# A change to a kernel

A Trainium2 kernel in Tile. Each change is traced through the code before it is run; then its result is given, and at the end why.

## The inputs

From the reference program:

~~~python
D_MODEL = 1024
BATCH = 1
SEQ = 1024
DEPTH = 1
DEC_BATCH = 8
DEC_SEQ = 8
PAST_LEN = 4096
PAGE_SIZE = 128
WINDOW = 128
A_HEADS = 8
A_KV_HEADS = 2
A_HEAD_DIM = 64
A_GROUP = A_HEADS // A_KV_HEADS
B_HEADS = 4
B_KEY_DIM = 128
B_VAL_DIM = 128
CONV_W = 4
DN_CHUNK = 64
CONV_DIM = B_HEADS * (2 * B_KEY_DIM + B_VAL_DIM)
D_FF = 2816
EPS = 1e-6
IN_SIZES = (A_HEADS * A_HEAD_DIM, A_KV_HEADS * A_HEAD_DIM, A_KV_HEADS * A_HEAD_DIM,
            CONV_DIM, B_HEADS * B_VAL_DIM, B_HEADS, B_HEADS, D_MODEL, D_MODEL)
IN_DIM = sum(IN_SIZES)
kernel_name = 'hybrid_swa_sink_gated_deltanet_macaron_step'
_drawn_inputs = setup_inputs
def setup_inputs(seed: int = 0) -> dict:
    key = jax.random.key(seed)
    ks = iter(jax.random.split(key, 32))
    def nrm(shape, scale=1.0):
        return scale * jax.random.normal(next(ks), shape, jnp.float32)
    def gain(n):
        return 1.0 + 0.02 * nrm((DEPTH, n))
    win_buf = min(WINDOW, PAST_LEN)
    dt = jnp.exp(jax.random.uniform(next(ks), (DEPTH, B_HEADS), jnp.float32, math.log(1e-3), math.log(1e-1)))
    return {
        'x_prompt': nrm((BATCH, SEQ, D_MODEL)),
        'x_sample': nrm((DEC_BATCH, DEC_SEQ, D_MODEL)),
        'cache_swa_k': nrm((DEPTH, DEC_BATCH, win_buf, A_KV_HEADS, A_HEAD_DIM)),
        'cache_swa_v': nrm((DEPTH, DEC_BATCH, win_buf, A_KV_HEADS, A_HEAD_DIM)),
        'state_conv': nrm((DEPTH, DEC_BATCH, CONV_W - 1, CONV_DIM)),
        'state_delta': nrm((DEPTH, DEC_BATCH, B_HEADS, B_KEY_DIM, B_VAL_DIM), 0.1),
        'ffn1_norm_pre': gain(D_MODEL),
        'ffn1_norm_post': gain(D_MODEL),
        'ffn1_w_up': nrm((DEPTH, D_MODEL, 2 * D_FF), D_MODEL ** -0.5),
        'ffn1_w_down': nrm((DEPTH, D_FF, D_MODEL), D_FF ** -0.5),
        'mix_norm_pre': gain(D_MODEL),
        'mix_norm_post': gain(D_MODEL),
        'w_in': nrm((DEPTH, D_MODEL, IN_DIM), D_MODEL ** -0.5),
        'attn_sinks': nrm((DEPTH, A_HEADS)),
        'conv_w': nrm((DEPTH, CONV_W, CONV_DIM), CONV_W ** -0.5),
        'dn_a_log': jnp.log(jax.random.uniform(next(ks), (DEPTH, B_HEADS), jnp.float32, 1.0, 16.0)),
        'dn_dt_bias': jnp.log(jnp.expm1(dt)),
        'dn_out_norm': gain(B_VAL_DIM),
        'w_branch_a': nrm((DEPTH, A_HEADS * A_HEAD_DIM, D_MODEL), (A_HEADS * A_HEAD_DIM) ** -0.5),
        'w_branch_b': nrm((DEPTH, B_HEADS * B_VAL_DIM, D_MODEL), (B_HEADS * B_VAL_DIM) ** -0.5),
        'w_out': nrm((DEPTH, D_MODEL, D_MODEL), D_MODEL ** -0.5),
        'ffn2_norm_pre': gain(D_MODEL),
        'ffn2_norm_post': gain(D_MODEL),
        'ffn2_w_up': nrm((DEPTH, D_MODEL, 2 * D_FF), D_MODEL ** -0.5),
        'ffn2_w_down': nrm((DEPTH, D_FF, D_MODEL), D_FF ** -0.5),
    }
def setup_inputs(seed=0):
    import zlib
    import numpy as np
    out = dict(_drawn_inputs(seed))
    spreads = {}
    factors = {'ffn1_norm_pre': 2.728,
     'ffn1_norm_post': 4.062,
     'mix_norm_post': 11.21,
     'attn_sinks': 4.174,
     'dn_out_norm': 12.219,
     'ffn2_norm_pre': 17.789,
     'ffn2_norm_post': 34.79}
    for name, (base, spread) in spreads.items():
        noise = np.random.default_rng([zlib.crc32(name.encode()), seed]).standard_normal(out[name].shape)
        drawn = base * np.exp(spread * noise) if base else spread * noise
        out[name] = __import__('jax').numpy.asarray(drawn.astype(out[name].dtype))
    for name, factor in factors.items():
        out[name] = (out[name] * factor).astype(out[name].dtype)
    return out
~~~

## The kernel

This version passes the check below. Parts that the changes do not touch are left out, as marked.

~~~python
from contextlib import ExitStack
import concourse.bass as bass
import concourse.tile as tile
from concourse import mybir
from concourse._compat import with_exitstack
F32 = mybir.dt.float32
F32R = mybir.dt.float32r
AF = mybir.ActivationFunctionType
ALU = mybir.AluOpType
AX = mybir.AxisListType
P = 128
KT = 8
NPR = 1024
NSM = 64
NT = NPR + NSM
CH = ((0, 384), (384, 768), (768, 1088))
NFF = 22
EPS = 1e-6
NEG = -1.0e30
C_TRI, C_NEG, C_AM, C_OFF = 0, 128, 256, 512
C_TRIS, C_NEGS, C_BONE, C_BLK, C_SMC, C_SMN = 640, 704, 768, 832, 840, 968
C_END = 968 + 128
V_N1A, V_N1B, V_MXA, V_MXB, V_N2A, V_N2B = 0, 8, 16, 24, 32, 40
V_CW, V_SK, V_SKS, V_AL, V_DT, V_DN = 48, 96, 104, 106, 110, 114
V_END = 115
U_K, U_V, U_Q, U_QKV, U_Z, U_GA = 0, 1, 2, 6, 18, 22
@with_exitstack
def body(ctx: ExitStack, tc: tile.TileContext, d):
    nc = tc.nc
    PS = bass.MemoryType.PSUM
    cp = ctx.enter_context(tc.tile_pool(name="cp", bufs=1))
    wp = ctx.enter_context(tc.tile_pool(name="wp", bufs=4))
    tp = ctx.enter_context(tc.tile_pool(name="tp", bufs=3))
    pp = ctx.enter_context(tc.tile_pool(name="pp", bufs=3, space=PS))
    dp = ctx.enter_context(tc.tile_pool(name="dp", bufs=1, space=bass.MemoryType.DRAM))
    xp = [ctx.enter_context(tc.tile_pool(name="xp", bufs=2))] * 3
    eye1 = cp.tile([P, 2 * P], F32, tag="eye1", name="eye1")
    vec = cp.tile([P, V_END], F32, tag="vec", name="vec")
    nc.sync.dma_start(vec, d["vec"])
    ident = eye1[:, 0:P]
    ones = eye1[:, P : 2 * P]
    xd = [dp.tile([P, KT, b - a], F32, tag=f"xd{c}", name=f"xd{c}") for c, (a, b) in enumerate(CH)]
    oad = dp.tile([4, P, NT], F32, tag="oad", name="oad")
    obd = dp.tile([4, P, NT], F32, tag="obd", name="obd")
    zd = dp.tile([4, P, NT], F32, tag="zd", name="zd")
    bd = [dp.tile([34, 32, 32], F32, tag=f"bd{i}", name=f"bd{i}") for i in range(12)]
    gd = dp.tile([16, P, NT], F32, tag="gd", name="gd")
    def half(pool, tag, dt, c, name):
        return pool[c].tile([P, 4, CH[c][1] - CH[c][0]], dt, tag=f"{tag}{c}", name=name, bufs=2)
    def whole(pool, tag, dt, c, name):
        return [half(pool, tag, dt, c, f"{name}{c}_{j}") for j in range(2)]
    def at(t, k):
        return t[k // 4][:, k % 4, :]
    def pairs(pool, name):
        return [(whole(pool, "A", F32R, c, f"{name}h"), whole(pool, "B", F32R, c, f"{name}l")) for c in range(3)]
    cnt = [0]
    def uid(s):
        cnt[0] += 1
        return f"{s}_{cnt[0]}"
    def t1():
        return tp.tile([P, 400], F32, tag="T1", name=uid("t1"), bufs=4)
    def t2():
        return tp.tile([P, 384], F32, tag="T2", name=uid("t2"), bufs=2)
    def t3():
        return s2b.tile([P, 384], F32, tag="T3", name=uid("t3"), bufs=2)
    def pa():
        return pp.tile([P, 512], F32, tag="pa", name=uid("pa"))
    def ph():
        return pp.tile([P, 512], F32, tag="ph", name=uid("ph"), bufs=2)
    def py():
        return pp.tile([P, 512], F32, tag="py", name=uid("py"), bufs=2)
    turn = [0]
    def pb():
        turn[0] += 1
        return (ph, py)[turn[0] % 2]()
    def load_w(src, name, parts=1, each=None):
        raw = wp.tile([P, KT, P], F32, tag="raw", name=f"r_{name}", bufs=2)
        hi = wp.tile([P, KT, P], F32R, tag="wh", name=f"h_{name}")
        lo = wp.tile([P, KT, P], F32R, tag="wl", name=f"l_{name}")
        w = KT // parts
        for i in range(parts):
            s = slice(i * w, i * w + w)
            nc.sync.dma_start(raw[:, s, :], src[:, s, :])
            if each:
                each(i)
            nc.scalar.copy(hi[:, s, :], raw[:, s, :])
            nc.vector.tensor_tensor(out=lo[:, s, :], in0=raw[:, s, :], in1=hi[:, s, :].bitcast(F32), op=ALU.subtract)
        return hi, lo
    def gemm(ps, w, xs, c, ks=range(KT), wk=None):
        hi, lo = w
        xh, xl = xs[c]
        n = CH[c][1] - CH[c][0]
        ks = list(ks)
        for i, k in enumerate(ks):
            j = k if wk is None else wk[i]
            first, last = i == 0, i == len(ks) - 1
            nc.tensor.matmul(ps[:, :n], hi[:, j, :], at(xh, k), start=first, stop=False)
            nc.tensor.matmul(ps[:, :n], hi[:, j, :], at(xl, k), start=False, stop=False)
            nc.tensor.matmul(ps[:, :n], lo[:, j, :], at(xh, k), start=False, stop=last)
    def newton(dst, ve, tmp):
        nc.scalar.activation(tmp, dst, AF.Square)
        nc.vector.tensor_tensor(out=tmp, in0=tmp, in1=ve, op=ALU.mult)
        nc.vector.tensor_scalar(out=tmp, in0=tmp, scalar1=-0.5, scalar2=1.5, op0=ALU.mult, op1=ALU.add)
        nc.vector.tensor_tensor(out=dst, in0=dst, in1=tmp, op=ALU.mult)
    epsc = cp.tile([P, 1], F32, tag="epsc", name="epsc")
    nc.vector.memset(epsc, EPS)
    seed = cp.tile([P, 1], F32, tag="seed", name="seed")
    nc.scalar.activation(seed, epsc, AF.Abs_reciprocal_sqrt)
    def po_tile():
        return pp.tile([P, 512], F32, tag="po", name=uid("po"), bufs=1)
    def rtemp(pool, tag, bufs):
        return pool.tile([P, 384], F32, tag=tag, name=uid(tag), bufs=bufs)
    def rms(pool, src, n, dst, scale, nk, urgent=True):
        acc = rtemp(pool, "P1", 2)
        nc.scalar.activation(acc[:, :n], src(0), AF.Square)
        for k in range(1, nk):
            sq = rtemp(pool, "P2", 4)
            if not urgent and k % 2:
                nc.gpsimd.tensor_tensor(out=sq[:, :n], in0=src(k), in1=src(k), op=ALU.mult)
            else:
                nc.scalar.activation(sq[:, :n], src(k), AF.Square)
            nc.vector.tensor_tensor(out=acc[:, :n], in0=acc[:, :n], in1=sq[:, :n], op=ALU.add)
        ps = po_tile()
        with tc.high_priority(offset=4000 if urgent else 0):
            nc.tensor.matmul(ps[:, :n], ones, acc[:, :n], start=True, stop=True)
        tmp = rtemp(pool, "P2", 4)
        nc.scalar.activation(dst, ps[:, :n], AF.Abs_reciprocal_sqrt, scale=scale, bias=epsc)
        nc.vector.tensor_scalar(out=acc[:, :n], in0=ps[:, :n], scalar1=scale, scalar2=EPS, op0=ALU.mult, op1=ALU.add)
        newton(dst, acc[:, :n], tmp[:, :n])
    def split(src, hi, lo):
        nc.scalar.copy(hi, src)
        nc.vector.tensor_tensor(out=lo, in0=src, in1=hi.bitcast(F32), op=ALU.subtract)
    def make_xn(x, xs, wcol, c):
        xh, xl = xs[c]
        for k in range(KT):
            wv = vec[:, wcol + k : wcol + k + 1]
            nc.scalar.activation(at(xh, k), at(x, k), AF.Copy, scale=wv)
            nc.vector.scalar_tensor_tensor(
                out=at(xl, k), in0=at(x, k), scalar=wv, in1=at(xh, k).bitcast(F32), op0=ALU.mult, op1=ALU.subtract
            )
    def post_x(pool, name):
        return [whole(pool, "B", F32, c, name) for c in range(3)]
    def post(pool, ys, gain, xr, xsrc, out=None):
        for c, (a, b) in enumerate(CH):
            n = b - a
            y = ys[c]
            for j in range(2):
                nc.sync.dma_start(xr[c][j], xsrc[c][:, 4 * j : 4 * j + 4, :])
            ry = rtemp(pool, "ry", 2)
            rms(pool, lambda k: at(y, k), n, ry[:, :n], 1.0 / 1024.0, KT)
            for k in range(KT):
                nc.vector.scalar_tensor_tensor(
                    out=at(y, k), in0=at(y, k), scalar=gain[:, k : k + 1], in1=ry[:, :n], op0=ALU.mult, op1=ALU.mult
                )
                eng = nc.vector if out and c == 2 and k % 2 else nc.gpsimd
                eng.tensor_tensor(out=at(y, k), in0=at(y, k), in1=at(xr[c], k), op=ALU.add)
                if out and k % 2:
                    nc.sync.dma_start(out[c][:, k - 1 : k + 1, :], y[k // 4][:, k % 4 - 1 : k % 4 + 1, :])
            yield c
    def spill(y, dst):
        for j in range(2):
            nc.sync.dma_start(dst[:, 4 * j : 4 * j + 4, :], y[j])
    def ffn(up, down, xs, r, pool, tagname, first=None, ahead=None, tail=2):
        y = [whole(pool, "A", F32, c, f"y{tagname}") for c in range(3)]
        G = 2
        NG = NFF // G
        def updo(hh, hl, wg, wu, c, warm=False):
            a, b = CH[c]
            n = b - a
            pg, pu = pa(), pa()
            gemm(pg, wg, xs, c)
            gemm(pu, wu, xs, c)
            s = t1()
            u = t2()
            nc.vector.tensor_tensor(out=s[:, :n], in0=pg[:, :n], in1=r[c], op=ALU.mult)
            nc.scalar.activation(s[:, :n], s[:, :n], AF.Silu)
            if warm:
                nc.scalar.activation(seed, s[:, 0:1], AF.Abs_reciprocal_sqrt, scale=0.0, bias=epsc)
            nc.vector.tensor_tensor(out=u[:, :n], in0=pu[:, :n], in1=r[c], op=ALU.mult)
            nc.vector.tensor_tensor(out=s[:, :n], in0=s[:, :n], in1=u[:, :n], op=ALU.mult)
            nc.scalar.copy(hh, s[:, :n])
            nc.vector.tensor_tensor(out=hl, in0=s[:, :n], in1=hh.bitcast(F32), op=ALU.subtract)
        def downdo(g, hs, wd, c):
            a, b = CH[c]
            n = b - a
            for k in range(KT):
                ps = pb()
                for i in range(G):
                    hi, lo = wd[i]
                    hh, hl = hs[i]
                    nc.tensor.matmul(ps[:, :n], hi[:, k, :], hh, start=i == 0, stop=False)
                    nc.tensor.matmul(ps[:, :n], hi[:, k, :], hl, start=False, stop=False)
                    nc.tensor.matmul(ps[:, :n], lo[:, k, :], hh, start=False, stop=i == G - 1)
                if g == 0:
                    nc.scalar.copy(at(y[c], k), ps[:, :n])
                else:
                    nc.vector.tensor_tensor(out=at(y[c], k), in0=ps[:, :n], in1=at(y[c], k), op=ALU.add)
        def ldu(f, which):
            return load_w(up[which * NFF + f], uid(f"u{tagname}"))
        def ldd(f):
            return load_w(down[f].rearrange("p (k m) -> p k m", m=P), uid(f"d{tagname}"))
        def hq(h, i):
            return h[:, 2 * i, :], h[:, 2 * i + 1, :]
        for g in range(NG - tail):
            fs = [g * G + i for i in range(G)]
            h = [half(pool, "B", F32R, c, f"h{tagname}{g}_{c}") for c in range(3)]
            if g == 0:
                ws = first() if first else [(ldu(f, 0), ldu(f, 1)) for f in fs]
                for c in range(3):
                    for i in range(G):
                        updo(*hq(h[c], i), *ws[i], c)
                        if i == 0 and first:
# ... lines 213 to 229 left out
    wabr = cp.tile([P, KT, 8], F32, tag="wabr", name="wabr")
    wab = cp.tile([P, KT, 16], F32R, tag="wab", name="wab")
    hv1 = cp.tile([P, KT], F32, tag="hv1", name="hv1")
    hv2 = cp.tile([P, KT], F32, tag="hv2", name="hv2")
    nc.vector.tensor_scalar_mul(hv1, vec[:, V_N1B : V_N1B + KT], 0.5)
    nc.vector.tensor_scalar_mul(hv2, vec[:, V_N2B : V_N2B + KT], 0.5)
    def rtile(name):
        return [cp.tile([P, b - a], F32, tag=f"r{c}", name=f"{name}{c}") for c, (a, b) in enumerate(CH)]
    xn1 = pairs(xp, "xa")
    r1 = rtile("r1")
    def region(name, bufs):
        return (
            tc.tile_pool(name=f"{name}a", bufs=bufs, side="left", reuse_waits="tile"),
            tc.tile_pool(name=f"{name}b", bufs=bufs, side="right", reuse_waits="tile"),
        )
    g1 = region("s1", 2)
    with g1[0] as s1a, g1[1] as pt:
        s1 = [s1a, s1a, pt]
        x0 = [whole(s1, "A", F32, c, "x0") for c in range(3)]
        def load_x(c, k):
            nc.sync.dma_start(x0[c][k // 4][:, k % 4 : k % 4 + 2, :], d[f"x{c}"][:, k : k + 2, :])
        def ahead(c):
            if c < 3:
                if c > 0:
                    make_xn(x0[c], xn1, V_N1A, c)
                rms(pt, lambda k: at(x0[c], k), CH[c][1] - CH[c][0], r1[c], 1.0 / 1024.0, KT, urgent=False)
        def first():
# ... lines 257 to 260 left out
            make_xn(x0[0], xn1, V_N1A, 0)
            with tc.high_priority(offset=500):
                ahead(0)
            w1 = [(wg, wu), (load_w(d["up1"][1], "wg1"), load_w(d["up1"][NFF + 1], "wu1"))]
# ... lines 265 to 269 left out
        def unit(u, name):
            return load_w(win[u], name)
        nc.sync.dma_start(wabr, d["wab"])
        nc.scalar.copy(wab[:, :, 0:8], wabr)
        nc.vector.tensor_tensor(out=wab[:, :, 8:16], in0=wabr, in1=wab[:, :, 0:8].bitcast(F32), op=ALU.subtract)
        y1, xr1 = ffn(d["up1"], d["dn1"], xn1, r1, s1, "a", first=first, ahead=ahead)
        wk = unit(U_K, "k")
# ... lines 277 to 285 left out
    SL = [(s2a if k < 11 else s2b).tile([P, NT], F32, tag=f"s{k}", name=f"s{k}") for k in range(16)]
    cst = s2b.tile([P, C_END], F32, tag="cst", name="cst")
    nc.sync.dma_start(cst, d["cst"])
    YA = SL[2:6] + SL[0:2] + SL[6:8]
    HA = SL[8:16]
    atok = cp.tile([P, 9, 8], F32, tag="atok", name="atok")
    nc.vector.memset(atok, 0.0)
    kT, vT = YA[4], YA[5]
    qs = cp.tile([P, 8, 4, 8], F32, tag="qs", name="qs")
    def do_ab(c):
# ... lines 296 to 303 left out
        ab = t1()
        with tc.high_priority(offset=20000):
            nc.vector.tensor_tensor(out=ab[:16, :n], in0=ps[:16, :n], in1=r2[c][:16, :], op=ALU.mult)
        pst = pb()
# ... lines 308 to 314 left out
    def do_kv(dst, w, c):
        a, b = CH[c]
        ps = pa()
        gemm(ps, w, xn2, c)
        with tc.high_priority(offset=20000):
            nc.vector.tensor_tensor(out=dst[:, a:b], in0=ps[:, : b - a], in1=r2[c], op=ALU.mult)
    def do_q(t, w, c):
# ... lines 322 to 324 left out
        e = min(b, NPR)
        with tc.high_priority(offset=20000):
            nc.vector.scalar_tensor_tensor(
                out=YA[t][:, a:e], in0=ps[:, : e - a], scalar=0.125, in1=r2[c][:, : e - a], op0=ALU.mult, op1=ALU.mult
            )
        if b > NPR:
# ... lines 331 to 335 left out
    hvd = cp.tile([P, 1], F32, tag="hvd", name="hvd")
# ... lines 337 to 353 left out
    for nm, w in (("a", 36), ("x", 36), ("e", 36), ("u", 36), ("w", 36), ("z", 36), ("g", 36), ("beta", 36), ("bh", 36), ("gc", 36), ("gl", 36), ("kds", 36), ("bg", 36), ("gtot", 32), ("gts", 32), ("nea", 4)):
        tk[nm] = s2b.tile([P, w], F32, tag=f"tk_{nm}", name=f"tk_{nm}")
    def v94(t):
        return t.rearrange("p (c h) -> p c h", h=4)
# ... lines 358 to 397 left out
    nc.scalar.activation(tk["gts"], psg[:, 128:160], AF.Exp)
    nc.vector.tensor_tensor(out=tk["kds"], in0=tk["gl"], in1=tk["gc"], op=ALU.subtract)
    nc.scalar.activation(tk["kds"], tk["kds"], AF.Exp)
    nc.scalar.activation(tk["gtot"], tk["gl"][:, 0:32], AF.Exp)
    nc.scalar.activation(tk["bg"], tk["gc"], AF.Exp)
    nc.vector.tensor_tensor(out=tk["bg"], in0=tk["bg"], in1=tk["beta"], op=ALU.mult)
    vtok = YA[6]
    vts = cp.tile([NSM, P], F32, tag="vts", name="vts")
    for hlf in range(2):
        ps = py()
        for j in range(4):
            n = hlf * 4 + j
            nc.tensor.transpose(ps[:, j * P : (j + 1) * P], vT[:, n * P : (n + 1) * P], ident)
        nc.scalar.copy(vtok[:, hlf * 512 : hlf * 512 + 512], ps)
    ps = py()
    nc.tensor.transpose(ps[:NSM, :P], vT[:, NPR:NT], ident)
    nc.scalar.copy(vts, ps[:NSM, :P])
    for b in range(8):
        nc.sync.dma_start(d["vso"][b, 120:128, :], vts[b * 8 : b * 8 + 8, :])
    def st():
        return cp.tile([P, 16], F32, tag="st", name=uid("st"), bufs=4)
    sbr = YA[7][:, :1024].rearrange("p (i c) -> p i c", c=512)
    ptr = YA[5][:, :1024].rearrange("p (i c) -> p i c", c=512)
    def softmax(s3, sk, sm, j):
        w = s3.shape[2]
        nc.vector.tensor_reduce(out=sm[:, 0:j], in_=s3, op=ALU.max, axis=AX.X)
        nc.vector.tensor_tensor(out=sm[:, 0:j], in0=sm[:, 0:j], in1=sk, op=ALU.max)
        nc.vector.tensor_tensor(out=sm[:, 4 : 4 + j], in0=sk, in1=sm[:, 0:j], op=ALU.subtract)
        nc.vector.tensor_scalar_mul(sm[:, 2 : 2 + j], sm[:, 0:j], -1.0)
        nc.scalar.activation(sm[:, 4 : 4 + j], sm[:, 4 : 4 + j], AF.Exp)
# ... lines 428 to 435 left out
    def att_s(it):
        n, g2, tp2 = items[it]
        lo, hi = 64 * g2, 64 * g2 + 64
        k0 = 128 if n == 0 else 0
        ps = py()
        for j in range(2):
            nc.tensor.matmul(
                ps[:, j * 256 + k0 : j * 256 + 256],
                YA[tp2 * 2 + j][lo:hi, n * P : n * P + P],
                kT[lo:hi, (n - 1) * P + k0 : (n + 1) * P],
                start=True,
                stop=True,
# ... lines 448 to 457 left out
    def att_o(it):
        n, g2, tp2 = items[it]
        lo, hi = 64 * g2, 64 * g2 + 64
        sb = sbr[:, it % 2, :]
        if n not in pos:
            pos[n] = po_tile()
        po = pos[n]
        pt = py()
        h2s = (1,) if n == 0 else (0, 1)
        for h2 in h2s:
# ... lines 468 to 471 left out
        ptb = ptr[:, it % 2, :]
        nc.scalar.copy(ptb[:, h2s[0] * 256 : 512], pt[:, h2s[0] * 256 : 512])
        for h2 in h2s:
            blk = n - 1 + h2
            nc.tensor.matmul(
                po[lo:hi, tp2 * 256 : tp2 * 256 + 256],
                vtok[:, blk * P + lo : blk * P + hi],
                ptb[:, h2 * 256 : h2 * 256 + 256],
                start=h2 == h2s[0],
                stop=h2 == 1,
            )
        if g2 == 1 and tp2 == 1:
            for t in range(4):
                nc.scalar.copy(YA[t][:, n * P : n * P + P], po[:, t * P : t * P + P])
    def attention_prompt():
        for it in range(len(items)):
            att_s(it)
            if it > 0:
                att_o(it - 1)
        att_o(len(items) - 1)
        for t in range(4):
            nc.sync.dma_start(oad[t, :, :NPR], YA[t][:, :NPR])
    def attention_sample():
        kc, vc = YA[5], YA[7]
        nc.sync.dma_start(vc[:, :NPR].rearrange("p (b c) -> p b c", c=P), d["vc"].rearrange("b k c -> k b c"))
        nc.sync.dma_start(kc[:, :NPR].rearrange("p (b c) -> p b c", c=P), d["kc"])
        pos = po_tile()
        for it in range(4):
            bg2, g2 = it // 2, it % 2
            lo, hi = 64 * g2, 64 * g2 + 64
            ps = py()
            for b4 in range(4):
                b = bg2 * 4 + b4
                ql = qs[lo:hi, b, :, :].rearrange("p t k -> p (t k)")
                nc.tensor.matmul(ps[32 * b4 : 32 * b4 + 32, 0:128], ql, kc[lo:hi, b * P : b * P + P], start=True, stop=True)
                nc.tensor.matmul(ps[32 * b4 : 32 * b4 + 32, 128:192], ql, kT[lo:hi, NPR:NT], start=True, stop=True)
            sb = YA[6][:, it * 256 : it * 256 + 192]
            nc.vector.tensor_tensor(out=sb[:, 0:128], in0=ps[:, 0:128], in1=cst[:, C_SMC : C_SMC + P], op=ALU.add)
            nc.vector.tensor_tensor(
                out=sb[:, 128:192], in0=ps[:, 128:192], in1=cst[:, C_SMN + bg2 * NSM : C_SMN + bg2 * NSM + NSM], op=ALU.add
            )
            softmax(sb.unsqueeze(1), vec[:, V_SKS + g2 : V_SKS + g2 + 1], st(), 1)
            pt = py()
            nc.tensor.transpose(pt[:, 0:128], sb[:, 0:128], ident)
            nc.tensor.transpose(pt[:NSM, 128:256], sb[:, 128:192], ident)
            ptb = YA[0][:, it * 256 : it * 256 + 256]
            nc.scalar.copy(ptb[:, 0:128], pt[:, 0:128])
            nc.scalar.copy(ptb[:NSM, 128:256], pt[:NSM, 128:256])
            nc.tensor.matmul(
                pos[lo:hi, bg2 * 128 : bg2 * 128 + 128], vts[:, lo:hi], ptb[:NSM, 128:256], start=True, stop=False
            )
            for b4 in range(4):
                b = bg2 * 4 + b4
                nc.tensor.matmul(
                    pos[lo:hi, bg2 * 128 + 32 * b4 : bg2 * 128 + 32 * b4 + 32],
                    vc[:, b * P + lo : b * P + hi],
                    ptb[:, 32 * b4 : 32 * b4 + 32],
                    start=False,
                    stop=b4 == 3,
                )
        obs = YA[1][:, :256]
        nc.vector.tensor_copy(
            obs.rearrange("p (t b k) -> p t b k", t=4, b=8), pos[:, :256].rearrange("p (b t k) -> p t b k", t=4, b=8)
        )
        nc.sync.dma_start(oad[:, :, NPR:NT].rearrange("t p q -> p t q"), obs.rearrange("p (t q) -> p t q", t=4))
    ncv = cp.tile([P, 12, 3], F32, tag="ncv", name="ncv")
    nc.vector.memset(ncv, 0.0)
    def conv_unit(u, dst):
        w = unit(U_QKV + u, f"qkv{u}")
        cw = [vec[:, V_CW + u * 4 + j : V_CW + u * 4 + j + 1] for j in range(4)]
        for c, (a, b) in enumerate(CH):
# ... lines 543 to 547 left out
            pre = t1()
            with tc.high_priority(offset=20000):
                nc.vector.tensor_tensor(out=pre[:, 3 : 3 + m], in0=ps[:, :m], in1=r2[c][:, :m], op=ALU.mult)
            nc.vector.tensor_copy(pre[:, 0:3], ncv[:, u, 0:3])
# ... lines 552 to 559 left out
            if c == 2:
                pres = pre[:, 300:388].rearrange("p (b t) -> p b t", t=11)
                sc = cp.tile([P, 24], F32, tag="sc", name=uid("sc"), bufs=2)
                nc.sync.dma_start(sc, d["scv"][:, u, :])
                sn = cp.tile([P, 27], F32, tag="sn", name=uid("sn"), bufs=2)
# ... lines 565 to 584 left out
    def colsum_rsqrt(src, sq, ve, rr, tmp, scale, ps):
        nc.scalar.activation(sq, src, AF.Square)
        for a, b in ((0, 512), (512, 1024), (1024, NT)):
            pq = ps()
            nc.tensor.matmul(pq[:, : b - a], ones, sq[:, a:b], start=True, stop=True)
            nc.scalar.activation(ve[:, a:b], pq[:, : b - a], AF.Identity, scale=scale, bias=epsc)
        nc.scalar.activation(rr, ve, AF.Abs_reciprocal_sqrt)
        newton(rr, ve, tmp)
    def l2(x, A, l2s, ps):
        colsum_rsqrt(x, A[4], A[3], A[5], A[6], 0.25, ps)
        nc.vector.scalar_tensor_tensor(out=x, in0=x, scalar=0.5 * l2s, in1=A[5], op0=ALU.mult, op1=ALU.mult)
    def z_unit(h):
        w = unit(U_Z + h, f"z{h}")
        for c, (a, b) in enumerate(CH):
            n = b - a
            ps = pa()
            gemm(ps, w, xn2, c)
            z = t1()
            with tc.high_priority(offset=20000):
                nc.vector.tensor_tensor(out=z[:, :n], in0=ps[:, :n], in1=r2[c], op=ALU.mult)
            sg = t3()
            nc.scalar.activation(sg[:, :n], z[:, :n], AF.Tanh, scale=0.5)
            nc.vector.scalar_tensor_tensor(out=z[:, :n], in0=sg[:, :n], scalar=1.0, in1=z[:, :n], op0=ALU.add, op1=ALU.mult)
            nc.sync.dma_start(zd[h, :, a:b], z[:, :n])
    def gate_do(i, w, c):
        a, b = CH[c]
        n = b - a
        ps = pa()
        gemm(ps, w, xn2, c)
        z = t1()
        with tc.high_priority(offset=20000):
            nc.vector.tensor_tensor(out=z[:, :n], in0=ps[:, :n], in1=r2[c], op=ALU.mult)
            nc.scalar.activation(z[:, :n], z[:, :n], AF.Tanh, scale=0.5)
        nc.sync.dma_start(gd[i, :, a:b], z[:, :n])
    def gate_unit(i):
        w = unit(U_GA + i, f"ga{i}")
        for c in range(3):
            gate_do(i, w, c)
    def delta_head(h, A, ps):
        q, k, v, M, L, U, QK, R = A
        ar = R[:, :NPR].rearrange("p (i c) -> p i c", c=P)
        mq = s2b.tile([P, 2 * NSM], F32, tag="mq", name=f"mq{h}", bufs=2)
        def tile_of(c):
            w = P if c < 8 else NSM
            return w, slice(c * P, c * P + w), c * 4 + h
        l2(q, A, P ** -0.5, ps)
        l2(k, A, 1.0, ps)
        def wide(t, c0):
            return t[:, c0 * P : c0 * P + 512]
        D, E = R[:, 0:512], R[:, 512:1024]
        for c0 in (0, 4):
# ... lines 636 to 643 left out
            for i in range(4):
                w, cs, ix = tile_of(c0 + i)
                nc.vector.scalar_tensor_tensor(
# ... lines 647 to 649 left out
                    in1=cst[:, C_NEG : C_NEG + P],
                    op0=ALU.subtract,
                    op1=ALU.add,
                )
# ... lines 654 to 660 left out
            for i in range(4):
                w, cs, ix = tile_of(c0 + i)
                nc.tensor.matmul(pk[:, i * P : i * P + P], k[:, cs], k[:, cs], start=True, stop=True)
            nc.scalar.copy(D, pt)
            for i in range(4):
                w, cs, ix = tile_of(c0 + i)
# ... lines 667 to 674 left out
        for c in range(8, 9):
# ... lines 676 to 682 left out
            nc.vector.scalar_tensor_tensor(
                out=Ds, in0=p[:w, 0:w], scalar=tk["gc"][:w, ix : ix + 1], in1=neg, op0=ALU.subtract, op1=ALU.add
            )
            nc.scalar.activation(Ds, Ds, AF.Exp)
# ... lines 687 to 691 left out
            DT = ar[:w, 6, :w]
            nc.scalar.copy(DT, p[:w, 384 : 384 + w])
            nc.vector.scalar_tensor_tensor(
                out=M[:w, cs], in0=p[:w, 128 : 128 + w], scalar=tk["beta"][:w, ix : ix + 1], in1=DT, op0=ALU.mult, op1=ALU.mult
# ... lines 696 to 709 left out
        for c0 in (0, 4):
            for t in (k, v):
                p = ps()
                for i in range(4):
                    nc.tensor.transpose(p[:, i * P : i * P + P], t[:, (c0 + i) * P : (c0 + i + 1) * P], ident)
                nc.scalar.copy(wide(t, c0), p)
        nc.vector.memset(Ld, 0.0)
        nc.vector.memset(U[:34, 0:1024:33], 1.0)
        for j in range(31):
# ... lines 719 to 725 left out
            )
            nc.vector.tensor_tensor(out=Ld[:, j + 1 :, 0 : j + 1], in0=Ld[:, j + 1 :, 0 : j + 1], in1=tv, op=ALU.subtract)
        nc.sync.dma_start(bl, Ld)
        Ut = Md
# ... lines 730 to 733 left out
        for b in range(4):
            bs = slice(32 * b, 32 * b + 32)
            nc.sync.dma_start(L3[bs, :, bs], bl[8 * b : 8 * b + 8].rearrange("c r s -> r c s"))
            nc.sync.dma_start(U3[bs, :, bs], bu[8 * b : 8 * b + 8].rearrange("c r s -> r c s"))
        for b in range(2):
            nc.sync.dma_start(U[32 * b : 32 * b + 32, NPR + 32 * b : NPR + 32 * b + 32], bu[32 + b])
        def scale_u(c, Ub):
            w, cs, ix = tile_of(c)
            nc.vector.tensor_scalar_mul(Ub, U[:w, cs], tk["bg"][:w, ix : ix + 1])
            nc.scalar.mul(U[:w, cs], U[:w, cs], tk["bh"][:w, ix : ix + 1])
        for c0 in (0, 4):
            X = D
            Xh = X[:64, :].rearrange("p (i c) -> p i c", c=P)[:, :, 0:64]
            cl = [(c0 + i) * P for i in range(4)]
            p1 = ps()
            for i, a in enumerate(cl):
                nc.tensor.matmul(p1[:, i * P : i * P + P], M[:, a : a + P], U[:, a : a + P], start=True, stop=True)
            nc.scalar.copy(X, p1)
            p2, p3 = ps(), ps()
            for i, a in enumerate(cl):
                nc.tensor.matmul(p2[:, i * P : i * P + P], L[:, a : a + P], X[:, i * P : i * P + P], start=True, stop=True)
            for i, a in enumerate(cl):
                nc.tensor.matmul(p3[:, i * P : i * P + P], X[:, i * P : i * P + P], L[:, a : a + P], start=True, stop=True)
            nc.vector.tensor_tensor(out=wide(U, c0), in0=wide(U, c0), in1=p2, op=ALU.subtract)
            nc.vector.tensor_tensor(out=wide(L, c0), in0=wide(L, c0), in1=p3, op=ALU.subtract)
            p4 = ps()
            for i, a in enumerate(cl):
                nc.tensor.matmul(
                    p4[:64, i * 64 : i * 64 + 64], M[64:128, a : a + 64], U[64:128, a + 64 : a + P], start=True, stop=True
                )
            nc.scalar.copy(Xh, p4[:64, 0:256].rearrange("p (i c) -> p i c", c=64))
            for i, a in enumerate(cl):
                nc.tensor.matmul(
                    p4[:64, 256 + i * 64 : 320 + i * 64], L[0:64, a : a + 64], X[:64, i * P : i * P + 64], start=True, stop=True
                )
            nc.scalar.mul(U3[0:64, c0 : c0 + 4, 64:128], p4[:64, 256:512].rearrange("p (i c) -> p i c", c=64), -1.0)
            for i in range(4):
                scale_u(c0 + i, E[:, i * P : i * P + P])
            p5 = ps()
            for i, a in enumerate(cl):
                nc.tensor.matmul(p5[:, i * P : i * P + P], k[:, a : a + P], E[:, i * P : i * P + P], start=True, stop=True)
            nc.scalar.mul(wide(M, c0), p5, -1.0)
        w, cs, ix = tile_of(8)
        p = ps()
        nc.tensor.transpose(p[:w, 0:128], k[:, cs], ident)
        nc.tensor.transpose(p[:w, 128:256], v[:, cs], ident)
        nc.scalar.copy(ar[:w, 6:8, :], p[:w, 0:256].rearrange("p (i c) -> p i c", c=P))
        Ub = ar[:w, 5, :w]
        scale_u(8, Ub)
        p5 = ps()
        nc.tensor.matmul(p5[:, :w], ar[:w, 6, :], Ub, start=True, stop=True)
        nc.scalar.mul(mq[:, :NSM], p5[:, :w], -1.0)
        S0 = L[:, :NPR].rearrange("p (b e) -> p b e", e=P)
        nc.sync.dma_start(S0, d["sd"][:, h].rearrange("b p e -> p b e"))
        S = None
        for c in range(8):
            w, cs, ix = tile_of(c)
            p = ps()
            nc.tensor.matmul(p[:, 0:128], U[:, cs], v[:, cs], start=True, stop=c == 0)
            if c > 0:
                nc.tensor.matmul(p[:, 0:128], M[:, cs], S, start=False, stop=True)
            vns = ar[:, c % 2, :]
            nc.vector.tensor_scalar_mul(vns, p[:, 0:128], tk["kds"][:, ix : ix + 1])
            vn = ar[:, 2 + c % 2, :]
            nc.scalar.copy(vn, p[:, 0:128])
            nc.tensor.matmul(p[:, 128:256], k[:, cs], vns, start=True, stop=True)
            S2 = ar[:, 4 + c % 2, :]
            if c > 0:
                nc.vector.scalar_tensor_tensor(
                    out=S2, in0=S, scalar=tk["gtot"][:, ix : ix + 1], in1=p[:, 128:256], op0=ALU.mult, op1=ALU.add
                )
            else:
                nc.vector.tensor_copy(S2, p[:, 128:256])
            po = ps()
            if c > 0:
                nc.tensor.matmul(po[:, 0:128], S, q[:, cs], start=True, stop=False)
            nc.tensor.matmul(po[:, 0:128], vn, QK[:, cs], start=c == 0, stop=True)
            nc.scalar.copy(QK[:, cs], po[:, 0:128])
            S = S2
        nc.sync.dma_start(d["dpo"][h], S)
        ss = slice(NPR, NT)
        ix = 32 + h
        p = ps()
        pv = p[:, 0:128].rearrange("p (g b t) -> p b g t", g=2, t=8)
        mqv = mq.rearrange("p (g b t) -> p b g t", g=2, t=8)
        for b in range(8):
            nc.tensor.matmul(pv[:, b], S0[:, b, :], mqv[:, b], start=b == 0, stop=False)
        nc.tensor.matmul(p[:, 0:64], ar[:NSM, 7, :], U[:NSM, ss], start=False, stop=True)
        vnT = ar[:, 0, 0:64]
        nc.scalar.copy(ar[:, 0, :], p[:, 0:128])
        po = ps()
        nc.tensor.transpose(po[:NSM, 0:128], vnT, ident)
        vn, vns = ar[:NSM, 1, :], ar[:NSM, 2, :]
        nc.scalar.copy(vn, po[:NSM, 0:128])
        nc.vector.tensor_scalar_mul(vns, po[:NSM, 0:128], tk["kds"][:NSM, ix : ix + 1])
        nc.tensor.matmul(po[:, 128:192], vn, QK[:NSM, ss], start=True, stop=True)
        nc.vector.tensor_tensor(out=QK[:, ss], in0=po[:, 128:192], in1=ar[:, 0, 64:128], op=ALU.add)
        nc.gpsimd.tensor_tensor(
            out=S0, in0=S0, in1=tk["gts"][:, 8 * h : 8 * h + 8].unsqueeze(2).to_broadcast([P, 8, P]), op=ALU.mult
        )
        for hf in range(2):
            vm = k[:NSM, 512 * hf : 512 * hf + 512]
            nc.vector.tensor_tensor(
                out=vm.rearrange("p (b e) -> p b e", e=P),
                in0=vns.unsqueeze(1).to_broadcast([NSM, 4, P]),
                in1=cst[:NSM, C_BLK + 4 * hf : C_BLK + 4 * hf + 4].unsqueeze(2).to_broadcast([NSM, 4, P]),
                op=ALU.mult,
            )
            p6 = ps()
            nc.tensor.matmul(p6, ar[:NSM, 6, :], vm, start=True, stop=True)
            nc.vector.tensor_tensor(
                out=L[:, 512 * hf : 512 * hf + 512], in0=L[:, 512 * hf : 512 * hf + 512], in1=p6, op=ALU.add
            )
        nc.sync.dma_start(d["dso"][:, h].rearrange("b p e -> p b e"), S0)
        nc.sync.dma_start(U, zd[h])
        colsum_rsqrt(QK, q, k, v, M, 1.0 / P, ps)
        nc.vector.scalar_tensor_tensor(out=QK, in0=QK, scalar=hvd, in1=v, op0=ALU.mult, op1=ALU.mult)
        nc.gpsimd.tensor_tensor(out=QK, in0=QK, in1=U, op=ALU.mult)
        nc.sync.dma_start(obd[h], QK)
    def conv_head(h, A):
        for j in range(3):
            conv_unit(4 * j + h, A[j])
    attention_prompt()
    attention_sample()
    conv_head(0, HA)
    z_unit(0)
    delta_head(0, HA, ph)
    z_unit(1)
    conv_head(1, YA)
    delta_head(1, YA, py)
    z_unit(2)
    z_unit(3)
    for i in range(0, 2):
        gate_unit(i)
    conv_head(2, HA)
    delta_head(2, HA, ph)
    for i in range(2, 5):
        gate_unit(i)
    conv_head(3, YA)
    delta_head(3, YA, py)
    for i in range(5, 12):
        gate_unit(i)
    wg4 = [unit(U_GA + i, f"ga{i}") for i in range(12, 16)]
    for c in range(3):
        for i in range(4):
            gate_do(12 + i, wg4[i], c)
    g2[1].__exit__(None, None, None)
    g2[0].__exit__(None, None, None)
    g3 = region("s3", 2)
    s3a, pt = ctx.enter_context(g3[0]), ctx.enter_context(g3[1])
    s3 = [s3a, s3a, pt]
    oab = pairs(xp, "oab")
    m = pairs(s3, "m")
    for c, (a, b) in enumerate(CH):
        n = b - a
        for t in range(8):
            o = rtemp(pt, "P2", 4)
            nc.sync.dma_start(o[:, :n], (oad if t < 4 else obd)[t % 4, :, a:b])
            split(o[:, :n], at(oab[c][0], t), at(oab[c][1], t))
    def br(dd, w, c):
        a, b = CH[c]
        n = b - a
        pA, pB = pa(), pa()
        gemm(pA, w, oab, c, ks=range(0, 4))
        gemm(pB, w, oab, c, ks=range(4, 8))
        ga, gb = t1(), t2()
        nc.sync.dma_start(ga[:, :n], gd[dd, :, a:b])
        nc.sync.dma_start(gb[:, :n], gd[8 + dd, :, a:b])
        nc.vector.scalar_tensor_tensor(out=ga[:, :n], in0=ga[:, :n], scalar=1.0, in1=pA[:, :n], op0=ALU.add, op1=ALU.mult)
        nc.vector.scalar_tensor_tensor(out=gb[:, :n], in0=gb[:, :n], scalar=1.0, in1=pB[:, :n], op0=ALU.add, op1=ALU.mult)
        nc.vector.tensor_tensor(out=ga[:, :n], in0=ga[:, :n], in1=gb[:, :n], op=ALU.add)
        mh, ml = at(m[c][0], dd), at(m[c][1], dd)
        nc.scalar.mul(mh, ga[:, :n], 0.5)
        nc.vector.scalar_tensor_tensor(
            out=ml, in0=ga[:, :n], scalar=0.5, in1=mh.bitcast(F32), op0=ALU.mult, op1=ALU.subtract
        )
    for q4 in range(2):
        ws = [load_w(d["wbr"][q4 * 4 + i], f"br{q4 * 4 + i}") for i in range(4)]
        for c in range(3):
            for i in range(4):
                br(q4 * 4 + i, ws[i], c)
    y2 = [whole(xp, "A", F32, c, "y2") for c in range(3)]
    xr2 = post_x(xp, "xr2")
    for q4 in range(2):
        ws = [load_w(d["wo"][q4 * 4 + i], f"wo{q4 * 4 + i}") for i in range(4)]
        for c, (a, b) in enumerate(CH):
            for i in range(4):
                ps = pa()
                gemm(ps, ws[i], m, c)
                with tc.high_priority(offset=20000):
                    nc.scalar.copy(at(y2[c], q4 * 4 + i), ps[:, : b - a])
    xn3 = pairs(s3, "xc")
    r3 = rtile("r3")
    for c in post(pt, y2, vec[:, V_MXB : V_MXB + KT], xr2, xd):
        a, b = CH[c]
        make_xn(y2[c], xn3, V_N2A, c)
        rms(pt, lambda k: at(y2[c], k), b - a, r3[c], 1.0 / 1024.0, KT)
        spill(y2[c], xd[c])
    y3, xr3 = ffn(d["up2"], d["dn2"], xn3, r3, xp, "b")
    for c in post(pt, y3, hv2, xr3, xd, [d[f"yo{c}"] for c in range(3)]):
        pass
def _consts():
    import numpy as np
    c = np.zeros((P, C_END), np.float32)
    i = np.arange(P)
    neg = np.float32(NEG)
    tri = i[None, :] >= i[:, None]
    c[:, C_TRI : C_TRI + P] = tri
    c[:, C_NEG : C_NEG + P] = np.where(tri, np.float32(0), neg)
    c[:, C_AM : C_AM + P] = np.where(i[None, :] > i[:, None], np.float32(0), neg)
    c[:, C_AM + P : C_AM + 2 * P] = np.where(i[None, :] <= i[:, None], np.float32(0), neg)
    c[:, C_OFF : C_OFF + P] = (i[None, :] // 32) != (i[:, None] // 32)
    s = np.arange(NSM)
    same = (s[None, :] // 8) == (s[:, None] // 8)
    ts = same & (s[None, :] >= s[:, None])
    c[:NSM, C_TRIS : C_TRIS + NSM] = ts
    c[:NSM, C_NEGS : C_NEGS + NSM] = np.where(ts, np.float32(0), neg)
    c[:NSM, C_BONE : C_BONE + NSM] = same
    c[:NSM, C_BLK : C_BLK + 8] = (s[:, None] // 8) == np.arange(8)[None, :]
    c[:, C_SMC : C_SMC + P] = np.where(i[None, :] > (i[:, None] % 8), np.float32(0), neg)
    for bg in range(2):
        o = C_SMN + bg * NSM
        ok = ((s[None, :] // 8) == (bg * 4 + i[:, None] // 32)) & ((s[None, :] % 8) <= (i[:, None] % 8))
        c[:, o : o + NSM] = np.where(ok, np.float32(0), neg)
    return c
def kernel(**inputs):
    import numpy as np
    import concourse.bacc as _bacc
    import concourse.tile as _tile
    from concourse.bass_utils import run_bass_kernel_spmd as _run
    I = {k: np.asarray(v) for k, v in inputs.items()}
    L0 = lambda k: I[k][0]
    def feat(v):
        return v.reshape(-1, P).T
    def units(w):
        k = w.shape[0] // P
        return np.ascontiguousarray(w.reshape(k, P, -1, P).transpose(2, 1, 0, 3))
    arr = {}
    x = np.concatenate([I["x_prompt"].reshape(NPR, 1024), I["x_sample"].reshape(NSM, 1024)], 0)
    xt = np.ascontiguousarray(x.T).reshape(KT, P, NT).transpose(1, 0, 2)
    for c, (a, b) in enumerate(CH):
        arr[f"x{c}"] = np.ascontiguousarray(xt[:, :, a:b])
    arr["cst"] = _consts()
    arr["eye1"] = np.concatenate([np.eye(P, dtype=np.float32), np.ones((P, P), np.float32)], 1)
    sinks = L0("attn_sinks")
    rep = lambda v: np.broadcast_to(v[None, :], (P, v.shape[0]))
    pidx = np.arange(P)
    cols = [feat(L0(n)) for n in ("ffn1_norm_pre", "ffn1_norm_post", "mix_norm_pre", "mix_norm_post", "ffn2_norm_pre", "ffn2_norm_post")]
    cols.append(L0("conv_w").reshape(4, 12, P).transpose(2, 1, 0).reshape(P, 48))
    cols.append(rep(sinks))
    cols.append(np.stack([sinks[4 * g + (pidx // 8) % 4] for g in range(2)], 1))
    cols += [rep(L0("dn_a_log")), rep(L0("dn_dt_bias")), feat(L0("dn_out_norm"))]
    arr["vec"] = np.ascontiguousarray(np.concatenate(cols, 1))
    for n, a in (("1", "ffn1"), ("2", "ffn2")):
        arr["up" + n] = units(L0(a + "_w_up")).reshape(2 * NFF, P, KT, P)
        arr["dn" + n] = np.ascontiguousarray(L0(a + "_w_down")).reshape(NFF, P, 1024)
    w = L0("w_in")
    perm = np.concatenate([np.concatenate([np.arange(64 * t, 64 * t + 64), np.arange(64 * (t + 4), 64 * (t + 4) + 64)]) for t in range(4)])
    arr["wab"] = np.ascontiguousarray(w[:, 2816:2824].reshape(KT, P, 8).transpose(1, 0, 2))
    win = np.concatenate([w[:, 512:768], w[:, perm], w[:, 768:2816], w[:, 2824:]], 1)
    arr["win"] = units(win)
    wbr = np.concatenate([L0("w_branch_a")[perm], L0("w_branch_b")], 0)
    arr["wbr"] = units(wbr)
    arr["wo"] = units(L0("w_out"))
    arr["kc"] = np.ascontiguousarray(L0("cache_swa_k").reshape(8, P, P).transpose(2, 0, 1))
    arr["vc"] = np.ascontiguousarray(L0("cache_swa_v").reshape(8, P, P))
    arr["scv"] = np.ascontiguousarray(L0("state_conv").reshape(24, 12, P).transpose(2, 1, 0))
# ... lines 1001 to 1007 left out
    for n, a in arr.items():
        feed[f"in_{n}_dram"] = a
        d[n] = nc.dram_tensor(f"in_{n}_dram", a.shape, F32, kind="ExternalInput").ap()
    for n, s in outs.items():
        d[n] = nc.dram_tensor(f"out_{n}_dram", s, F32, kind="ExternalOutput").ap()
    with _tile.TileContext(nc) as tc:
        body(tc, d)
    r = _run(nc, [feed], core_ids=[0]).results[0]
# ... lines 1016 to 1031 left out
~~~

## The check

Each version is built for the chip and then run in the instruction-level simulator with its race detector on. The run must end, and the outputs must be finite and agree with the reference within bounds. A version can fail by a data race, a semaphore race, a deadlock, NaN or inf, wrong values, a read of memory that it has not written, or a refusal by the build. The simulator fills memory that was never written with NaN and refuses most reads of bytes that still belong to an earlier tile. Tile gives a tile its slot at its first write; tiles of one tag take their slots in the order in which the code first writes them, while other ready work may be reordered; a deadlock over slots is found when the kernel is built. The race detector takes semaphore waits and drains, with what follows from them, as order. Queue order serves between TensorE's matmuls and transposes, except in the row-tile case below; on another engine it does not order a compute instruction's write after an earlier compute instruction's read, whatever the distance. It also counts as data races, when nothing orders them, two engines on one PSUM bank and 32-partition quadrant, reads included; two matmuls from different row tiles of one tiling mode into one bank and quadrant; and two Pool instructions in which different Q7 cores both read or both write the same 16 partitions, the cores being counted from each operand's start partition. A wait on an engine's compute instruction covers its earlier compute instructions. Most reads of SBUF or PSUM bytes last written under another tensor's name are refused, padding included.

## Change 1, to the kernel above

~~~diff
--- before.py
+++ after.py
@@ -83,8 +83,9 @@
             nc.sync.dma_start(raw[:, s, :], src[:, s, :])
             if each:
                 each(i)
-            nc.scalar.copy(hi[:, s, :], raw[:, s, :])
-            nc.vector.tensor_tensor(out=lo[:, s, :], in0=raw[:, s, :], in1=hi[:, s, :].bitcast(F32), op=ALU.subtract)
+            with tc.high_priority(offset=20000):
+                nc.scalar.copy(hi[:, s, :], raw[:, s, :])
+                nc.vector.tensor_tensor(out=lo[:, s, :], in0=raw[:, s, :], in1=hi[:, s, :].bitcast(F32), op=ALU.subtract)
         return hi, lo
     def gemm(ps, w, xs, c, ks=range(KT), wk=None):
         hi, lo = w
@@ -856,23 +857,29 @@
     attention_prompt()
     attention_sample()
     conv_head(0, HA)
+    delta_head(0, HA, ph)
+    conv_head(1, YA)
     z_unit(0)
-    delta_head(0, HA, ph)
+    delta_head(1, YA, py)
     z_unit(1)
-    conv_head(1, YA)
-    delta_head(1, YA, py)
+    conv_head(2, HA)
     z_unit(2)
+    gate_unit(0)
+    delta_head(2, HA, ph)
+    gate_unit(1)
     z_unit(3)
-    for i in range(0, 2):
-        gate_unit(i)
-    conv_head(2, HA)
-    delta_head(2, HA, ph)
-    for i in range(2, 5):
-        gate_unit(i)
+    gate_unit(2)
     conv_head(3, YA)
     delta_head(3, YA, py)
-    for i in range(5, 12):
-        gate_unit(i)
+    gate_unit(3)
+    gate_unit(4)
+    gate_unit(5)
+    gate_unit(6)
+    gate_unit(7)
+    gate_unit(8)
+    gate_unit(9)
+    gate_unit(10)
+    gate_unit(11)
     wg4 = [unit(U_GA + i, f"ga{i}") for i in range(12, 16)]
     for c in range(3):
         for i in range(4):
~~~

### Trace

1. The diff, hunk by hunk.
 - Hunk 1, `load_w`: the `nc.scalar.copy` into `hi` and the vector subtract into `lo` move inside `tc.high_priority(offset=20000)`. Tags touched are `raw` (bufs=2), `wh` and `wl` (bufs=4 from `wp`). Shapes and slices stay.
 - Hunk 2, call sequence: `z_unit`, `conv_head`, `delta_head` and `gate_unit` calls are permuted. Touched, among others: DRAM tiles `zd` and `gd`, weight tags, `T1`, `T3`, the `pa`, `ph`, `py` banks, and the SBUF sets `HA` and `YA`.
 - The loops over `gate_unit` for 0..1, 2..4 and 5..11 become single calls 0..11. `wg4` stays last.

2. Hunk 1, data. For `parts=1`, w = 8 and s = 0:8. The DMA writes `raw[:, 0:8, :]`, ScalarE reads it and writes `hi`, VectorE reads `raw` and `hi` and writes `lo`. Could the priority lift the copy above its DMA? The copy reads `raw`, which the DMA writes, so a tracked read-after-write edge holds it; the subtract has edges on both `raw` and `hi`. Priority only picks among ready instructions. The engines and dtypes are unchanged: the fp32 view of `hi` is still read through `bitcast(F32)`.

3. Hunk 1, slots. Could the raised priority make a cycle over `wh` and `wl`? A group of four live weights, for example `wg4` with units 12 to 15, takes exactly four `wh` slots. The fifth user needs the release of the first, which comes after that one's last matmul. First writes within `wh` remain in code order, and so do those in `wl`. For weight i, `hi` is first written by the copy and `lo` by the subtract that depends on it, both in the same order i, i+1. With `raw` at two slots, `raw` i+2 waits for copy and subtract i. Copy i in turn needs a free `wh` slot, which earlier matmuls free, and of the weights these need only earlier ones. No printed edge runs from an earlier matmul to a later copy. A high-priority copy at the head of ScalarE can stall later ScalarE work if it is placed before its slot is free, but the scheduler emits it when ready. This hunk shows no cycle.

4. Hunk 2, new order written out: `conv_head(0, HA)`, `delta_head(0, HA, ph)`, `conv_head(1, YA)`, `z_unit(0)`, `delta_head(1, YA, py)`, `z_unit(1)`, `conv_head(2, HA)`, `z_unit(2)`, `gate_unit(0)`, `delta_head(2, HA, ph)`, `gate_unit(1)`, `z_unit(3)`, `gate_unit(2)`, `conv_head(3, YA)`, `delta_head(3, YA, py)`, then gates 3 to 11, then `wg4`.

5. SBUF sets. `conv_head(h, A)` fills A[0..2], which `delta_head` takes as q, k, v. Each `delta_head` is still preceded by the `conv_head` of the same h and same set: 0 and 2 on `HA`, 1 and 3 on `YA`. Between `conv_head(0, HA)` and `delta_head(0, HA, ph)` nothing else touches `HA`. `conv_head(1, YA)` overwrites tiles that attention used, and the tracked accesses order that, with attention still traced earlier. `conv_unit` is partly left out, but its position relative to its consumer is as required. This part closes.

6. Gates. `gate_do` writes `gd[i, :, a:b]`, and `br` reads `gd[dd]` and `gd[8 + dd]` after region s3 opens. The set 0..11 plus 12..15 is complete: 0, 1, 2 around heads 2 and 3, then 3 to 11, then 12 to 15. Each row is written once before any read. The index sets agree with `gd` of 16 rows.

7. Does every reader of `zd` still come after its writer? The writer is in `z_unit`: `nc.sync.dma_start(zd[h, :, a:b], z[:, :n])`, for c = 0, 1, 2 covering columns 0:384, 384:768, 768:1088. The reader is near the end of `delta_head`: `nc.sync.dma_start(U, zd[h])`, all 1088 columns of row h. Then `nc.gpsimd.tensor_tensor(out=QK, in0=QK, in1=U, op=ALU.mult)` and `nc.sync.dma_start(obd[h], QK)`.
 - h = 0: the read is traced in call two, `z_unit(0)` is call four. The read comes first.
 - h = 1: the read is in call five, `z_unit(1)` is call six. The read comes first.
 - h = 2: `z_unit(2)` precedes `delta_head(2, HA, ph)`. In order.
 - h = 3: `z_unit(3)` precedes `delta_head(3, YA, py)`. In order.

8. Can the scheduler mend h = 0? Dependencies come from trace order of accesses. A read traced before the write yields a write-after-read edge, so the stores of `z_unit(0)` wait for the load of `zd[0]`; reordering cannot place them ahead. Does another line fill `zd` earlier? The only printed writer is the DMA in `z_unit`, and `zd` is created by `dp.tile([4, P, NT], F32, tag="zd", name="zd")` without initialisation. The first printed access to the whole tile would thus be the read of row 0. Some preceding lines are left out, but none printed suggests a second writer.

9. What does that read deliver? Row 0 of `zd`, 128 by 1088 floats, has no writer before it. The simulator holds NaN in unwritten bytes, and a read of unwritten memory is itself a named failure. If it were let through, `U` would be NaN, then `QK`, `obd[0]`, the branch gemm and every output. A NaN report would follow the bad read.

10. Remaining places. PSUM: `delta_head(0)` takes `ph`, `delta_head(1)` takes `py`, `z_unit` uses `pa`; all are pool tiles with tracked release. Tags `T1` and `T3` have local lifetimes inside each call. `mq`, bufs=2, rotates by h as before. Nothing here precedes step 9.

11. Weighing. Hunk 1 looks harmless and the gate permutation is complete. The moved `z_unit(0)` and `z_unit(1)` leave `nc.sync.dma_start(U, zd[h])` reading rows not yet written, on every schedule, first for h = 0. The forecast is a failure by a read of never-written memory, with NaN in the outputs as the nearest alternative label.

Verdict before the run: it reads memory that it has not written, or goes out of bounds (chance of passing: 2 in 100).

### Result

The version produced NaN or inf.

~~~text
NonfiniteError: zd_80 has 139264 nan elements, 100%
~~~

## Trying a fix

Steps 7 to 9 found it: `zd_80` is the tile `zd`, and 139264 is 128 x 1088, one whole row `zd[h]`, so 100% NaN fits row 0. `z_unit(0)` and `z_unit(1)` must each precede their own `delta_head`, so both calls are moved.

~~~diff
--- before.py
+++ after.py
@@ -858,9 +858,9 @@
     attention_sample()
     conv_head(0, HA)
+    z_unit(0)
     delta_head(0, HA, ph)
     conv_head(1, YA)
-    z_unit(0)
+    z_unit(1)
     delta_head(1, YA, py)
-    z_unit(1)
     conv_head(2, HA)
     z_unit(2)
~~~

Each `zd[h]` now has its three stores traced before its load, so Tile makes the load wait for them; heads 2 and 3 already did. No tile, tag or slot is added, and the later interleaving and the raised priority in `load_w` remain. The risk left is a race that the NaN hid, or a slot deadlock, as the order of first writes in `T1`, `T3` and the weight tags shifts a little. A pass is likely. Chance of passing: 88 in 100.

The patched version passed the check.

The pass confirms the cause: with both calls moved, rows 0 and 1 of `zd` are stored before they are loaded. The patch cures the fault. It gives up only the later places of `z_unit(0)` and `z_unit(1)`; heads 2 and 3 needed no mending. The raised priority in `load_w` passed along with it but was not tested alone, and the patched version was not run on a chip.

## Why change 1 failed

The rule is that a tracked dependency follows the order in which the accesses are traced: a store traced after a load waits for it and cannot supply it. This comes from how Tile tracks accesses; the order of the calls comes from the code, and the NaN fill from the stated check. Before the change, `z_unit(0)` and `z_unit(1)` stood ahead of their heads. A chip would be harmed too (not run): the gate for heads 0 and 1 would be whatever DRAM held.

The trace in hindsight. Step 7 decided it, with step 8 showing that the scheduler cannot mend the order. Step 3 is false in "No printed edge runs from an earlier matmul to a later copy": with `wh` at bufs=4, copy i waits for a free slot, which the matmuls of earlier weights release, as the same step says earlier. Step 9 is false in "every output": `d["dpo"]`, `d["dso"]` and `d["vso"]` do not pass through `obd`. The verdict named a read of unwritten memory, while the run reported the same fault under the NaN label, which step 11 had kept as the alternative; the message names the DRAM tile and not an output. The patched version keeps the raised priority in `load_w`, so the doubt about a slot cycle there is settled for that version's order of calls. Step 5 leans partly on the left-out body of `conv_unit`.

To carry over. When calls that communicate through a tile are permuted, pair each indexed read such as `zd[h]` with its writer for the same index in trace order, because a dependency tracker preserves that order and cannot move the writer ahead.
